# A change to a kernel

A Trainium2 kernel in raw Bass. Each change is traced through the code before it is run; then its result is given, and at the end why.

## The inputs

From the reference program:

~~~python
D_MODEL = 1024
BATCH = 1
SEQ = 256
DEPTH = 2
DEC_BATCH = 8
DEC_SEQ = 8
PAST_LEN = 2048
PAGE_SIZE = 128
GDN_HEADS = 4
GDN_DK = 128
GDN_DV = 128
CONV_W = 4
HG_HEADS = 4
HG_DK = 128
HG_DV = 128
RET_HEADS = 4
RET_DK = 128
RET_DV = 256
ROPE_BASE = 10000.0
D_FF = 4 * D_MODEL
CHUNK = 64
EPS = 1e-6
GDN_QK = GDN_HEADS * GDN_DK
GDN_V = GDN_HEADS * GDN_DV
GDN_CONV_DIM = 2 * GDN_QK + GDN_V
HG_K = HG_HEADS * HG_DK
HG_V = HG_HEADS * HG_DV
RET_K = RET_HEADS * RET_DK
RET_V = RET_HEADS * RET_DV
SPLITS = (GDN_CONV_DIM, GDN_V, GDN_HEADS, GDN_HEADS, HG_K, HG_K, HG_V, HG_V, RET_K, RET_K, RET_V, RET_V, D_MODEL, D_MODEL, D_MODEL)
N_IN = GDN_CONV_DIM + GDN_V + 2 * GDN_HEADS + 2 * HG_K + 2 * HG_V + 2 * RET_K + 2 * RET_V + 3 * D_MODEL
kernel_name = "hybrid_gdn_hgrn2_retention_decoder_step"
_drawn_inputs = setup_inputs
def setup_inputs(seed: int = 0) -> dict:
    key = jax.random.key(seed)
    ks = jax.random.split(key, 24)
    def nrm(k, shape, scale):
        return scale * jax.random.normal(k, shape, jnp.float32)
    dt = jnp.exp(jax.random.uniform(ks[9], (DEPTH, GDN_HEADS), jnp.float32, math.log(1e-3), math.log(1e-1)))
    return {
        "x_prompt": nrm(ks[0], (BATCH, SEQ, D_MODEL), 1.0),
        "x_sample": nrm(ks[1], (DEC_BATCH, DEC_SEQ, D_MODEL), 1.0),
        "state_gdn": nrm(ks[2], (DEPTH, DEC_BATCH, GDN_HEADS, GDN_DK, GDN_DV), 0.3),
        "state_gdn_conv": nrm(ks[3], (DEPTH, DEC_BATCH, CONV_W - 1, GDN_CONV_DIM), 1.0),
        "state_hgrn": nrm(ks[4], (DEPTH, DEC_BATCH, HG_HEADS, HG_DK, HG_DV), 0.3),
        "state_ret": nrm(ks[5], (DEPTH, DEC_BATCH, RET_HEADS, RET_DK, RET_DV), 1.0),
        "norm_mix": 1.0 + nrm(ks[6], (DEPTH, D_MODEL), 0.02),
        "norm_ffn": 1.0 + nrm(ks[7], (DEPTH, D_MODEL), 0.02),
        "norm_final": 1.0 + nrm(ks[8], (D_MODEL,), 0.02),
        "w_in": nrm(ks[10], (DEPTH, D_MODEL, N_IN), D_MODEL ** -0.5),
        "gdn_conv": nrm(ks[11], (DEPTH, CONV_W, GDN_CONV_DIM), 0.5),
        "gdn_a_log": jnp.log(jax.random.uniform(ks[12], (DEPTH, GDN_HEADS), jnp.float32, 1.0, 16.0)),
        "gdn_dt_bias": dt + jnp.log(-jnp.expm1(-dt)),
        "gdn_norm": 1.0 + nrm(ks[13], (DEPTH, GDN_DV), 0.02),
        "hgrn_lb": nrm(ks[14], (DEPTH, HG_K), 0.5),
        "hgrn_norm": 1.0 + nrm(ks[15], (DEPTH, HG_DV), 0.02),
        "w_br_gdn": nrm(ks[16], (DEPTH, GDN_V, D_MODEL), GDN_V ** -0.5),
        "w_br_hgrn": nrm(ks[17], (DEPTH, HG_V, D_MODEL), HG_V ** -0.5),
        "w_br_ret": nrm(ks[18], (DEPTH, RET_V, D_MODEL), RET_V ** -0.5),
        "w_out": nrm(ks[19], (DEPTH, D_MODEL, D_MODEL), D_MODEL ** -0.5),
        "w_up": nrm(ks[20], (DEPTH, D_MODEL, D_FF), D_MODEL ** -0.5),
        "w_down": nrm(ks[21], (DEPTH, D_FF, D_MODEL), D_FF ** -0.5),
    }
def setup_inputs(seed=0):
    import zlib
    import numpy as np
    out = dict(_drawn_inputs(seed))
    spreads = {}
    factors = {'norm_final': 27.067, 'gdn_norm': 52.542, 'hgrn_norm': 61.431, 'norm_ffn': 4.675}
    for name, (base, spread) in spreads.items():
        noise = np.random.default_rng([zlib.crc32(name.encode()), seed]).standard_normal(out[name].shape)
        drawn = base * np.exp(spread * noise) if base else spread * noise
        out[name] = __import__('jax').numpy.asarray(drawn.astype(out[name].dtype))
    for name, factor in factors.items():
        out[name] = (out[name] * factor).astype(out[name].dtype)
    return out
~~~

## The kernel

This version passes the check below. Parts that the changes do not touch are left out, as marked.

~~~python
import math
from contextlib import ExitStack
import numpy as np
import concourse.bass as bass
from concourse import mybir
from concourse.alu_op_type import AluOpType as ALU
ACT = mybir.ActivationFunctionType
F32 = mybir.dt.float32
U8 = mybir.dt.uint8
P = 128
DEPTH = 2
D = 1024
KT = D // P
SEQ, SB, ST = 256, 8, 8
T = SEQ + SB * ST
HEADS = 4
DV_RET = 256
# ... lines 18 to 20 left out
CHUNKS = ((0, P), (P, P), (SEQ, SB * ST))
SAMPLE = 2
HIST = 3
RAW_P = HIST + SEQ
RAW_S = HIST + ST
RAW = RAW_P + SB * RAW_S
CONV = RAW - HIST
LEVELS = (1, 2, 4, 8, 16, 32, 64)
# ... lines 29 to 40 stand in the diff
BA_COLUMN = 2048
PAR = {}
# ... lines 43 to 55 left out
def shape_constants():
# ... lines 57 to 68 left out
    half = P // 2
# ... lines 70 to 92 left out
    for lv, h in enumerate(LEVELS):
        pair = (i[:, None] // (2 * h)) == (i[None, :] // (2 * h))
        up = pair & (i[:, None] % (2 * h) < h) & (i[None, :] % (2 * h) >= h)
# ... lines 96 to 99 left out
UNITS = []
UNIT_AT = {}
# ... lines 102 to 108 left out
for _kind, _slots, _tiles in (
# ... lines 110 to 112 left out
        ("g_c", ["g_c0", "g_c1"], 4), ("gate_b", ["gate_b0", "gate_b1"], 4), ("br_b", ["br_b"], 8),
        ("gate_c", ["gate_c0", "gate_c1"], 4), ("br_c", ["br_c0", "br_c1"], 4), ("out", ["out0", "out1"], 4),
# ... lines 115 to 124 stand in the diff
TEMP_ORDER = {u: n for n, u in enumerate(TEMP_UNITS)}
SILU_NO = {u: n for n, u in enumerate(u for u in TEMP_UNITS if UNITS[u][0] in SILU_KINDS)}
ROT_NO = {u: n for n, u in enumerate(u for u in TEMP_UNITS if UNITS[u][0] not in SILU_KINDS)}
EXP_BOUND = 1e18
TABLE_SET = "natural_log_exp_and_others"
# ... lines 130 to 136 stand in the diff
    for item, w in zip(core, slack):
        out.append(item)
        sum_ += w
        upto = int(sum_ * len(units) / sum(slack) + 0.5)
        out += units[done:upto]
        done = upto
    return out + units[done:]
def levels_of(c):
    return 3 if c == SAMPLE else 7
GDN_CORE = []
for _c in range(3):
    GDN_CORE += [("g_bc", _c), ("g_gram", _c)]
    for _lv in range(1, levels_of(_c)):
# ... lines 150 to 156 stand in the diff
    for _lv in range(levels_of(_c)):
        if _lv + 1 < levels_of(_c):
# ... lines 159 to 171 stand in the diff
        out += [item] + ([("square", norm, m - 1)] if m else [])
    return out + [("square", norm, len(units) - 1), ("rms", norm)]
GDN_TAIL = [("g_s", _h) for _h in range(HEADS)]
SCHEDULE = ([("scale", 0)] + _raw[0:4] + [("conv", 0)] + _raw[4:8] + [("silu", 0), ("conv", 1)] + _raw[8:12]
            + merge([("silu", 1), ("conv", 2)] + [("l2", m) for m in range(8)] + [("silu", 2)], unit_list("f_b", "z_a"))
            + unit_list("ba") + [("ba",)]
# ... lines 178 to 186 stand in the diff
def nth(*item):
    return STAGE_NO[item] + 1
def trunk(nc, x_in, wpack, wba, par_in, nfin_in, lbd_in, const_in, mask_in, st_conv, st_gdn, st_hg, st_ret,
          y_out, o_conv, o_gdn_p, o_hg_p, o_ret_p, o_gdn_s, o_hg_s, o_ret_s):
# ... lines 191 to 206 stand in the diff
        act = arena[:, RAWN:RAWN + 12 * T].rearrange("p (m t) -> p m t", m=12)
        _o = RAWN + 12 * T
        zA = arena[:, _o:_o + 4 * T].rearrange("p (m t) -> p m t", m=4)
        _o += 4 * T
        newc = arena[:, _o:_o + 324].rearrange("p (m b t) -> p m b t", m=12, b=9)
# ... lines 212 to 229 stand in the diff
        temp = sb("temp", [P, 2, T])
        hist = temp[:, :, :].rearrange("p a t -> p (a t)")[:, 0:288]
        cst = sb("cst", [P, NCONST])
        masks = sb("masks", [P, 15, P], U8)
        parAll = sb("parAll", [P, DEPTH, NPAR])
# ... lines 235 to 241 stand in the diff
        eg = sb("eg", [P, 4, P])
        DT = sb("DT", [P, 4, P])
# ... lines 244 to 257 left out
        _tail = [arena[:, 8192 + 1024 * i:8192 + 1024 * i + 1024] for i in range(2)]
        _own = [sst[:, i].rearrange("p b v -> p (b v)") for i in range(2)]
# ... lines 260 to 265 stand in the diff
        def K(i):
            return ps[:, BANKS + i, :]
# ... lines 268 to 288 left out
        def chunk(ap, c):
            t0, n = CHUNKS[c]
# ... lines 291 to 296 left out
            return ap.rearrange("p m (b t) -> p m b t", b=SB)
        def blocks(ap, half):
# ... lines 299 to 311 stand in the diff
        wba_loaded = sem("wba_loaded")
        conv_ready = sem("conv_ready")
# ... lines 314 to 349 left out
        g_gated = sem("g_gated")
# ... lines 351 to 380 left out
        h_gated = sem("h_gated")
# ... lines 382 to 395 left out
        r_gated = sem("r_gated")
# ... lines 397 to 409 left out
        merged_added = sem("merged_added")
        hid_ready = sem("hid_ready")
        conv_out = sem("conv_out")
        gdn_out = sem("gdn_out")
# ... lines 414 to 416 left out
        ret_moved = [sem(f"ret_moved{i}") for i in range(8)]
# ... lines 418 to 426 left out
        def unit_no(u):
            return u + 1
        def bank_no(u):
            return u // BANKS + 1
        with nc.Block() as block:
            @block.sync
            def _(sp):
# ... lines 434 to 439 left out
                for s in range(AHEAD):
                    sp.dma_start(ring[:, s, :], wpack[0, s]).then_inc(slots_ahead, 16)
                sp.wait_ge(slots_ahead, 16 * AHEAD)
            @block.tensor
            def _(pe):
                pe.wait_ge(x_squared, 1)
# ... lines 446 to 449 left out
            def _(pool):
# ... lines 451 to 456 stand in the diff
                dve.wait_ge(loaded, 96)
# ... lines 458 to 473 left out
                nc.vector.tensor_tensor(llb, m, lbt[:, 8:12], ALU.subtract).then_inc(dve_seq, 1)
# ... lines 475 to 482 left out
            def _(a):
# ... lines 484 to 490 stand in the diff
                nc.scalar.activation(lbt[:, 8:12], lbt[:, 16:20], ACT.Abs).then_inc(act_seq, 1)
                a.wait_ge(act_seq, s(act_seq))
                nc.scalar.activation(lbt[:, 8:12], lbt[:, 8:12], ACT.Exp, scale=-1.0).then_inc(act_seq, 1)
# ... lines 494 to 496 left out
                nc.scalar.activation(rs[:], K(0)[:, 0:T], ACT.Ln, bias=C("eps"), scale=1.0 / D).then_inc(act_seq, 1)
# ... lines 498 to 500 left out
        def clear_semaphores():
            with nc.Block() as block:
                @block.gpsimd
                def _(pool):
# ... lines 505 to 508 left out
        with nc.Fori(0, DEPTH) as layer:
            with nc.Block() as block:
                @block.sync
# ... lines 512 to 582 stand in the diff
                            last = mm(K4(bank, rows, n_out)[:, hd, :], lhs(hd), rhs(hd), start=True, stop=True)
                        return last
                    for item in SCHEDULE:
# ... lines 586 to 588 left out
                        elif kind == "square":
                            norm, m = args
                            pe.wait_ge(x_squared, nth(*item))
# ... lines 592 to 829 left out
                def _(a):
# ... lines 831 to 837 left out
                    def rsqrt_of(out, src, scale, bias=None):
                        fn(out, src, ACT.Ln, bias=C("eps"), scale=scale).then_inc(act_seq, 1)
                        a.wait_ge(act_seq, s(act_seq))
# ... lines 841 to 847 stand in the diff
                            if m == 0:
                                a.wait_ge(unit_done, unit_no(UNIT_AT["gate_c", 7] if norm else UNIT_AT["up", 31]))
                            fn(h[:, m, :], x[:, m, :], ACT.Square).then_inc(x_squared, 1)
                        elif kind == "rms":
                            a.wait_ge(sumsq_ready, nth(*item))
                            rsqrt_of(rs[:], K(0)[:, 0:T], 1.0 / D).then_inc(rms_ready, 1)
                        elif kind == "unit":
# ... lines 855 to 861 stand in the diff
                                fn(raw[:, i, HIST:RAW_P], bank[:, 0:SEQ], ACT.Copy).then_inc(act_seq, 1)
                                a.wait_ge(act_seq, s(act_seq))
                                fn(raw[:, i, RAW_P:].rearrange("p (b t) -> p b t", b=SB)[:, :, HIST:],
                                               bank[:, SEQ:T].rearrange("p (b t) -> p b t", b=SB), ACT.Copy).then_inc(bank_read[u % BANKS], 1)
                                a.wait_ge(bank_read[u % BANKS], bank_no(u))
# ... lines 867 to 882 stand in the diff
                                    before = TEMP_UNITS[j - 2]
                                    if before in SILU_NO:
                                        a.wait_ge(bank_read[before % BANKS], bank_no(before))
                                    else:
                                        a.wait_ge(temp_used, ROT_NO[before] + 1)
                                if k in SILU_KINDS:
                                    fn(temp[:, j % 2, :], bank[:, 0:T], ACT.Exp, scale=-1.0).then_inc(temp_ready, 1)
# ... lines 890 to 1072 left out
                def _(dve):
                    v = Steps()
                    tt, ts, stt = nc.vector.tensor_tensor, nc.vector.tensor_scalar, nc.vector.scalar_tensor_tensor
                    nc.vector.tensor_copy(par[:], parAll[:, bass.ds(layer, 1), :].rearrange("p a n -> p (a n)")).then_inc(par_ready, 1)
# ... lines 1077 to 1080 left out
                        return tt(S3[:, 4:8, :], S3[:, 4:8, :], hi, ALU.add)
                    def fourb(ap):
# ... lines 1083 to 1096 stand in the diff
                            bank = ps[:, u % BANKS, :]
                            if k == "ba":
                                dve.wait_ge(unit_done, unit_no(u))
                                nc.vector.tensor_copy(bab[:, 0:2, :], bank[:, 0:16].rearrange("p (c n) -> p c n", c=2)).then_inc(dve_seq, 1)
                                dve.wait_ge(dve_seq, v(dve_seq))
                                nc.vector.tensor_copy(bab[0:64, 2, :], bank[0:64, 16:24]).then_inc(bank_read[u % BANKS], 1)
                                dve.wait_ge(bank_read[u % BANKS], bank_no(u))
                            elif k in SILU_KINDS:
# ... lines 1105 to 1113 left out
                                dst = {"z_a": zA, "z_b": zB, "q_b": qB, "g_c": gC}[k][:, i, :]
# ... lines 1115 to 1117 left out
                            elif k in ("q_c", "k_c"):
# ... lines 1119 to 1123 left out
                                dst = (qC if k == "q_c" else kC)[:, i, :]
# ... lines 1125 to 1380 left out
                        elif kind == "r_o":
# ... lines 1382 to 1385 left out
                            for hd in range(HEADS):
                                Sh = S_ret[:, hd * DV_RET:(hd + 1) * DV_RET]
                                src = K((4, 0)[hd // 2])[:, (hd % 2) * DV_RET:(hd % 2 + 1) * DV_RET]
# ... lines 1389 to 1418 left out
                def _(pool):
                    pl = Steps()
# ... lines 1421 to 1429 left out
                            .then_inc(hg_moved[i], 16)
                    def store_ret(i):
# ... lines 1432 to 1453 stand in the diff
                                pool.wait_ge(bank_read[u % BANKS], bank_no(u))
                                tt(merged[:, i, :], merged[:, i, :], gate[:, i, :], ALU.add).then_inc(merged_added, 1)
# ... lines 1456 to 1463 stand in the diff
                            if g < 2:
                                sqr = (kB, zB)[g]
                                part = act[:, 4 * g:4 * g + 4, :]
                                tt(sqr[:], part, part, ALU.mult).then_inc(l2sq_ready, 1)
                            else:
                                for b in range(9):
                                    o = SEQ if b == 0 else RAW_P + RAW_S * (b - 1) + ST
                                    nc.gpsimd.tensor_copy(newc[:, :, b, :], raw[:, :, o:o + HIST]).then_inc(pool_seq, 1)
                                    pool.wait_ge(pool_seq, pl(pool_seq))
# ... lines 1473 to 1621 left out
        with nc.Block() as block:
            @block.vector
            def _(dve):
# ... lines 1625 to 1628 left out
            def _(sp):
# ... lines 1630 to 1636 left out
def _slots(w, k_tiles):
    return w.reshape(k_tiles, P, -1).transpose(1, 0, 2).reshape(P, -1)
def kernel(**inputs):
# ... lines 1640 to 1645 left out
    def features(z):
        z = z.reshape(z.shape[:-1] + (-1, P))
# ... lines 1648 to 1667 stand in the diff
        s, e = PAR[name]
# ... lines 1669 to 1676 left out
    lb = features(a["hgrn_lb"])
# ... lines 1678 to 1684 stand in the diff
        "st_gdn": _np.ascontiguousarray(a["state_gdn"].transpose(0, 3, 2, 1, 4).reshape(DEPTH, P, 4096)),
# ... lines 1686 to 1690 left out
    args = [nc.dram_tensor("d_" + k, z.shape, _mybir.dt.from_np(z.dtype), kind="ExternalInput").ap() for k, z in arrays.items()]
# ... lines 1692 to 1703 left out
    return tuple(_np.ascontiguousarray(z) for z in out)
~~~

## The check

Each version is built for the chip and then run in the instruction-level simulator with its race detector on. The run must end, and the outputs must be finite and agree with the reference within bounds. A version can fail by a data race, a semaphore race, a deadlock, NaN or inf, wrong values, a read of memory that it has not written, or a refusal by the build. The simulator fills memory that was never written with NaN and refuses most reads of bytes that still belong to an earlier tile.

## Change 1, to the kernel above

~~~diff
--- before.py
+++ after.py
@@ -29,12 +29,15 @@
 DIAG = 7
 NEG_BIG = -1e30
 SLOT = 4096
-RING = 3
-AHEAD = 2
+PIECE = SLOT // 4
+RING = 6
+AHEAD = 4
+SPLIT_RING = 3
 SLOT_NAMES = (["q_a", "k_a", "v_a", "f_b", "z_a", "q_b", "i_b", "z_b", "gate_a0", "gate_a1", "br_a", "q_c", "k_c",
                "v_c0", "v_c1", "g_c0", "g_c1", "gate_b0", "gate_b1", "br_b", "gate_c0", "gate_c1", "br_c0", "br_c1",
                "out0", "out1"] + [f"up{i}" for i in range(8)] + [f"down{i}" for i in range(8)])
 NSLOT = len(SLOT_NAMES)
+NPIECE = 4 * NSLOT
 W_IN_COLUMN = {"q_a": 0, "k_a": 512, "v_a": 1024, "z_a": 1536, "q_b": 2056, "f_b": 2568, "i_b": 3080, "z_b": 3592,
                "q_c": 4104, "k_c": 4616, "v_c0": 5128, "v_c1": 5640, "g_c0": 6152, "g_c1": 6664,
                "gate_a0": 7176, "gate_a1": 7688, "gate_b0": 8200, "gate_b1": 8712, "gate_c0": 9224, "gate_c1": 9736}
@@ -115,10 +118,27 @@
         ("up", [f"up{i}" for i in range(8)], 4), ("down", [f"down{i}" for i in range(8)], 1)):
     _units(_kind, _slots, _tiles)
 NU = len(UNITS)
-LAST_UNIT = {}
+TOKEN_MAJOR = ("i_b", "v_c")
+PIECES_OF = {}
+PIECE_END = {}
+_parts = 0
 for _u, (_k, _s, _m, _i) in enumerate(UNITS):
-    if _s is not None:
-        LAST_UNIT[_s] = _u
+    if _s is None:
+        PIECES_OF[_u] = []
+    elif _k in TOKEN_MAJOR:
+        PIECES_OF[_u] = [4 * _s + _q for _q in ((0, 1), (2,), (3,))[_m]]
+    elif _k == "down":
+        PIECES_OF[_u] = [4 * _s + _q for _q in range(4)]
+    elif _k in ("br_a", "br_b"):
+        PIECES_OF[_u] = [4 * _s + _m // 2]
+    else:
+        PIECES_OF[_u] = [4 * _s + _m]
+    for _p in PIECES_OF[_u]:
+        if (_k == "down" or _k in TOKEN_MAJOR) and _p % 4 < 3:
+            _parts += 1
+            PIECE_END[_p] = ("part", _parts, _u)
+        else:
+            PIECE_END[_p] = ("unit", _u, _u)
 BANKS = 3
 SILU_KINDS = ("z_a", "q_b", "z_b", "g_c")
 TEMP_UNITS = [u for u, x in enumerate(UNITS) if x[0] in SILU_KINDS + ("q_c", "k_c")]
@@ -130,7 +150,7 @@
 def unit_list(*kinds):
     return [("unit", u) for u, x in enumerate(UNITS) if x[0] in kinds]
 SLACK = {"g_bc": 4.0, "g_gram": 3.0, "g_p": 0.8, "g_z": 1.2, "g_s": 0.5, "h_m": 0.7, "h_l": 0.3, "r_s": 0.5, "l2": 0.3,
-         "conv": 3.0, "silu": 3.0}
+         "conv": 3.0, "silu": 3.0, "z_split": 0.0}
 def merge(core, units):
     slack = [SLACK.get(item[0], 1.0) for item in core]
     out, done, sum_ = [], 0, 0.0
@@ -150,7 +170,7 @@
         GDN_CORE += [("g_p", _c, _lv), ("g_z", _c, _lv)]
     GDN_CORE += [("g_ks", _c)] if _c else []
     GDN_CORE += [("g_ks2", _c)] if _c == SAMPLE else []
-    GDN_CORE += [("g_v", _c), ("g_o", _c), ("g_n", _c)]
+    GDN_CORE += [("g_v", _c), ("g_o", _c), ("g_n", _c), ("z_split", "a", _c)]
 HG_CORE = []
 for _c in range(3):
     HG_CORE += [("h_e", _c), ("h_l", _c, 0), ("h_t", _c)]
@@ -159,13 +179,18 @@
             HG_CORE.append(("h_l", _c, _lv + 1))
         HG_CORE.append(("h_m", _c, _lv))
     HG_CORE += [("h_o", _c)] if _c != SAMPLE else [("h_s", h) for h in range(HEADS)]
-    HG_CORE.append(("h_n", _c))
+    HG_CORE += [("h_n", _c), ("z_split", "b", _c)]
 RET_CORE = []
 for _c in range(3):
     RET_CORE += [("r_a", _c)]
     RET_CORE += [("r_o", _c)] if _c != SAMPLE else [("r_s", p) for p in range(2 * HEADS)]
-    RET_CORE += [("r_n", _c)]
+    RET_CORE += [("r_n", _c)] + ([("z_split", "c", i) for i in range(3)] if _c == SAMPLE else [])
 _raw = unit_list("raw")
+def one_behind(units, kind):
+    out = []
+    for m, item in enumerate(units):
+        out += [item] + ([(kind, m - 1)] if m else [])
+    return out + [(kind, len(units) - 1)]
 def with_squares(units, norm):
     out = []
     for m, item in enumerate(units):
@@ -178,9 +203,23 @@
             + merge(GDN_CORE, unit_list("q_b", "i_b", "z_b", "gate_a"))
             + [("h_f",)] + GDN_TAIL + unit_list("br_a")
             + merge(HG_CORE, unit_list("q_c", "k_c", "v_c", "g_c", "gate_b")) + unit_list("br_b")
-            + merge(RET_CORE, unit_list("gate_c")) + unit_list("br_c")
+            + merge(RET_CORE, unit_list("gate_c")) + one_behind(unit_list("br_c"), "m_split")
             + with_squares(unit_list("out"), 1) + [("scale", 1)]
-            + unit_list("up") + with_squares(unit_list("down"), 0))
+            + one_behind(unit_list("up"), "hid_split") + with_squares(unit_list("down"), 0))
+def with_splits(schedule):
+    before, after = {}, {}
+    for p in range(SPLIT_RING, NPIECE):
+        kind, _, u = PIECE_END[p - SPLIT_RING]
+        part_of_down = kind == "part" and UNITS[u][0] == "down"
+        (before if part_of_down else after).setdefault(u, []).append(("split", p))
+    out = [("split", 0)]
+    for item in schedule:
+        u = item[1] if item[0] == "unit" else None
+        out += before.get(u, []) + [item] + after.get(u, [])
+        if item == ("scale", 0):
+            out += [("split", p) for p in range(1, SPLIT_RING)]
+    return out
+SCHEDULE = with_splits(SCHEDULE)
 STAGE_NO = {}
 for _item in SCHEDULE:
     STAGE_NO[_item] = sum(1 for x in STAGE_NO if x[0] == _item[0])
@@ -191,16 +230,26 @@
     with ExitStack() as ctx:
         def sb(name, shape, dt=F32):
             return ctx.enter_context(nc.sbuf_tensor(name, shape, dt))
+        single_pass = {}
+        def sb_split(name, shape):
+            at = (nc.sbuf_base + 31) // 32 * 32
+            z = sb(name, shape)
+            single_pass[name] = nc.alloc_sbuf_tensor_at(name + "_r32", shape, mybir.dt.float32r, offset=at)
+            return z
         all_sems = []
         def sem(name):
             s = ctx.enter_context(nc.semaphore(name))
             all_sems.append(s)
             return s
-        ring = sb("ring", [P, RING, SLOT])
+        ring = sb_split("ring", [P, RING, PIECE])
+        w_high = sb_split("w_high", [P, SPLIT_RING, PIECE])
         x = sb("x", [P, KT, T])
-        h = sb("h", [P, KT, T])
+        h_pad = sb_split("h_low", [P, KT * T + 64])
+        h = h_pad[:, 0:KT * T].rearrange("p (m t) -> p m t", m=KT)
+        h_high_pad = sb_split("h_high", [P, KT * T + 64])
+        h_high = h_high_pad[:, 0:KT * T].rearrange("p (m t) -> p m t", m=KT)
         HID = 32 * T
-        arena = sb("arena", [P, HID])
+        arena = sb_split("arena", [P, HID])
         hid = arena[:, 0:32 * T].rearrange("p (m t) -> p m t", m=32)
         RAWN = 12 * RAW
         raw = arena[:, 0:RAWN].rearrange("p (m t) -> p m t", m=12)
@@ -212,18 +261,20 @@
         gstate = arena[:, 0:4096].rearrange("p (h b v) -> p h b v", h=4, b=8)
         qC = arena[:, 0:4 * T].rearrange("p (m t) -> p m t", m=4)
         kC = arena[:, 4 * T:8 * T].rearrange("p (m t) -> p m t", m=4)
+        gC_high = arena[:, 0:8 * T].rearrange("p (m t) -> p m t", m=8)
+        zA_high = act[:, 8:12, :]
         gC = arena[:, 8 * T:16 * T].rearrange("p (m t) -> p m t", m=8)
         vC = arena[:, 16 * T:16 * T + 3072].rearrange("p (c v) -> p c v", c=3)
-        merged = sb("merged", [P, KT, T])
-        gate = sb("gate", [P, KT, T])
+        merged = sb_split("merged", [P, KT, T])
+        gate = sb_split("gate", [P, KT, T])
         mflat = merged[:, :, :].rearrange("p m t -> p (m t)")
         gflat = gate[:, :, :].rearrange("p m t -> p (m t)")
         CV = gflat[:, 0:4 * CONV].rearrange("p (m t) -> p m t", m=4)
         CE = mflat[:, 0:4 * CONV].rearrange("p (m t) -> p m t", m=4)
-        fB = sb("fB", [P, 4, T])
-        qB = sb("qB", [P, 4, T])
-        kB = sb("kB", [P, 4, T])
-        zB = sb("zB", [P, 4, T])
+        fB = sb_split("fB", [P, 4, T])
+        qB = sb_split("qB", [P, 4, T])
+        kB = sb_split("kB", [P, 4, T])
+        zB = sb_split("zB", [P, 4, T])
         iB = sb("iB", [P, 3, 512])
         t1, t2 = act[:, 0:4, :], act[:, 4:8, :]
         l2buf = lambda m: (kB, zB)[m // 4][:, m % 4, :]
@@ -235,7 +286,8 @@
         par = sb("par", [P, NPAR])
         nfin = sb("nfin", [P, KT])
         lb2 = sb("lb2", [P, DEPTH, HEADS])
-        wbaT = sb("wbaT", [P, 64])
+        wbaT = sb_split("wbaT", [P, 64])
+        wba_high = sb_split("wba_high", [P, 64])
         lbt = temp[:, 0, :]
         small = sb("small", [P, 160])
         rs = sb("rs", [P, T])
@@ -260,6 +312,12 @@
         _after = [z[:, :, :].rearrange("p m t -> p (m t)")[:, 0:1024] for z in (qB, kB, fB, zB)]
         hg_piece = _own + _tail
         ret_piece = _tail + _own + _after
+        _hid_high = [(0, gate), (8, merged), (16, qB), (20, kB), (24, fB), (28, zB)]
+        def hid_high(i):
+            start, z = [x for x in _hid_high if x[0] <= i][-1]
+            return z[:, i - start, :]
+        def r32(ap):
+            return bass.AP(single_pass[ap.tensor.name], ap.offset, ap.ap)
         def by_seq(piece):
             return piece.rearrange("p (b v) -> p b v", b=SB)
         ps = ctx.enter_context(nc.psum_tensor("ps", [P, 8, 512], F32))
@@ -299,13 +357,19 @@
             return ap.rearrange("p h (k t) -> p h k t", t=2 * half)
         loaded = sem("inputs_loaded")
         slot_in = [sem(f"slot{i}_loaded") for i in range(RING)]
+        w_high_ready, w_split = sem("w_high_ready"), sem("w_split")
+        piece_used = sem("piece_used")
         unit_done = sem("unit_done")
         bank_read = [sem(f"bank{i}_read") for i in range(BANKS)]
         act_seq, dve_seq, pool_seq = sem("act_seq"), sem("dve_seq"), sem("pool_seq")
         x_squared = sem("x_squared")
         sumsq_ready = sem("sumsq_ready")
         rms_ready = sem("rms_ready")
-        h_ready = sem("h_ready")
+        h_scaled, h_high_ready, h_ready = sem("h_scaled"), sem("h_high_ready"), sem("h_ready")
+        z_high_ready, z_split = sem("z_high_ready"), sem("z_split")
+        merged_high_ready, merged_ready = sem("merged_high_ready"), sem("merged_ready")
+        hid_squared, hid_high_ready = sem("hid_squared"), sem("hid_high_ready")
+        wba_high_ready, wba_ready = sem("wba_high_ready"), sem("wba_ready")
         hist_loaded = sem("hist_loaded")
         hist_placed = sem("hist_placed")
         par_ready = sem("par_ready")
@@ -451,6 +515,9 @@
                 pl = Steps()
                 nc.gpsimd.memset(small[:], 0.0).then_inc(pool_seq, 1)
                 pool.wait_ge(pool_seq, pl(pool_seq))
+                for z in (h_pad, h_high_pad):
+                    nc.gpsimd.memset(z[:, KT * T:], 0.0).then_inc(pool_seq, 1)
+                    pool.wait_ge(pool_seq, pl(pool_seq))
             @block.vector
             def _(dve):
                 v = Steps()
@@ -484,7 +551,7 @@
                 s = Steps()
                 a.preload_act_table_set(TABLE_SET)
                 a.wait_ge(loaded, 96)
-                nc.scalar.activation(h[:], x[:], ACT.Square).then_inc(x_squared, 1)
+                nc.scalar.activation(h, x[:], ACT.Square).then_inc(x_squared, 1)
                 a.wait_ge(f_temp2, 1)
                 nc.scalar.activation(lbt[:, 4:8], lbt[:, 16:20], ACT.Exp).then_inc(act_seq, 1)
                 a.wait_ge(act_seq, s(act_seq))
@@ -512,71 +579,100 @@
                 def _(sp):
                     sp.dma_start(wbaT[:], wba[bass.ds(layer, 1)].rearrange("a p n -> (a p) n")) \
                         .then_inc(wba_loaded, 16)
-                    for s in range(AHEAD, NSLOT):
+                    for s in range(AHEAD, NPIECE):
                         if s >= RING:
-                            sp.wait_ge(unit_done, LAST_UNIT[s - RING] + 1)
+                            end, number, _ = PIECE_END[s - RING]
+                            if end == "unit":
+                                sp.wait_ge(unit_done, unit_no(number))
+                            else:
+                                sp.wait_ge(piece_used, number)
                         sp.dma_start(ring[:, s % RING, :], wpack[bass.ds(layer, 1), s].rearrange("a p n -> (a p) n")) \
                             .then_inc(slot_in[s % RING], 16)
                     for s in range(AHEAD):
-                        sp.wait_ge(unit_done, LAST_UNIT[NSLOT + s - RING] + 1)
+                        end, number, _ = PIECE_END[NPIECE + s - RING]
+                        if end == "unit":
+                            sp.wait_ge(unit_done, unit_no(number))
+                        else:
+                            sp.wait_ge(piece_used, number)
                         sp.dma_start(ring[:, s, :], wpack[bass.ds(DEPTH - 1 - layer, 1), s].rearrange("a p n -> (a p) n")) \
                             .then_inc(slots_ahead, 16)
                     sp.wait_ge(slots_ahead, 16 * AHEAD)
                 @block.tensor
                 def _(pe):
                     mm = nc.tensor.matmul
+                    def product(out, w, x_, start, stop):
+                        mm(out, r32(w[0]), r32(x_[0]), start=start, stop=False)
+                        mm(out, r32(w[0]), r32(x_[1]), start=False, stop=False)
+                        return mm(out, r32(w[1]), r32(x_[0]), start=False, stop=stop)
+                    def parts(p):
+                        return (w_high[:, p % SPLIT_RING, :],
+                                ring[:, p % RING, :])
+                    def tokens(kt, t0):
+                        return (h_high_pad[:, kt * T + t0:kt * T + t0 + P], h_pad[:, kt * T + t0:kt * T + t0 + P])
                     def unit(u):
                         kind, slot, m, k = UNITS[u]
                         bank = ps[:, u % BANKS, :]
+                        if kind in TOKEN_MAJOR:
+                            if m == 0:
+                                for w in range(u, u + BANKS):
+                                    pe.wait_ge(bank_read[w % BANKS], w // BANKS)
+                            for p in PIECES_OF[u]:
+                                pe.wait_ge(w_split, p + 1)
+                                wp = [z.rearrange("p (k n) -> p k n", k=2) for z in parts(p)]
+                                for c, (t0, n) in enumerate(CHUNKS):
+                                    for q in range(2):
+                                        kt = 2 * (p % 4) + q
+                                        last = product(ps[:, (u - m + c) % BANKS, :], tokens(kt, t0), [z[:, q, :] for z in wp],
+                                                       kt == 0, kt == KT - 1)
+                                    if p % 4 == 3:
+                                        last.then_inc(unit_done, 1)
+                                if p % 4 < 3:
+                                    last.then_inc(piece_used, 1)
+                            return
                         if u >= BANKS:
                             pe.wait_ge(bank_read[u % BANKS], u // BANKS)
-                        if slot is not None:
-                            if slot >= AHEAD:
-                                pe.wait_ge(slot_in[slot % RING], 16 * (slot // RING + (slot % RING >= AHEAD)))
-                            w = ring[:, slot % RING, :]
                         if kind == "ba":
-                            pe.wait_ge(wba_loaded, 16)
-                            wb = wbaT[:].rearrange("p (k n) -> p k n", k=KT)
+                            pe.wait_ge(wba_ready, 1)
+                            wb = [z[:].rearrange("p (k n) -> p k n", k=KT) for z in (wba_high, wbaT)]
                             for c, (t0, n) in enumerate(CHUNKS):
                                 for kt in range(KT):
-                                    last = mm(bank[0:n, 8 * c:8 * c + 8], h[:, kt, t0:t0 + n], wb[:, kt, :],
-                                              start=(kt == 0), stop=(kt == KT - 1))
+                                    last = product(bank[:, 8 * c:8 * c + 8], tokens(kt, t0), [z[:, kt, :] for z in wb],
+                                                   kt == 0, kt == KT - 1)
                             last.then_inc(unit_done, 1)
                             return
-                        if kind in ("i_b", "v_c"):
-                            t0, n = CHUNKS[m]
-                            w3 = w.rearrange("p (k n) -> p k n", k=KT)
-                            for kt in range(KT):
-                                last = mm(bank[0:n, :], h[:, kt, t0:t0 + n], w3[:, kt, :],
-                                          start=(kt == 0), stop=(kt == KT - 1))
-                            last.then_inc(unit_done, 1)
-                            return
-                        nk, src = KT, h
+                        src_high, src_low = h_high, h
                         if kind == "br_a":
-                            nk, src = 4, zA
-                            pe.wait_ge(g_gated, 3)
+                            src_high, src_low = zA_high, zA
+                            pe.wait_ge(z_split, 3)
                         elif kind == "br_b":
-                            nk, src = 4, zB
-                            pe.wait_ge(h_gated, 3)
+                            src_high, src_low = fB, zB
+                            pe.wait_ge(z_split, 6)
                         elif kind == "br_c":
-                            src = gC
-                            pe.wait_ge(r_gated, 3)
-                        elif kind == "out":
-                            src = merged
-                            pe.wait_ge(merged_added, 2 * KT)
-                        elif kind == "down":
-                            nk, src = 32, hid
-                            pe.wait_ge(hid_ready, 32)
-                        elif kind == "up":
-                            ready = KT
-                        else:
-                            ready = 0
-                        w3 = w.rearrange("p (k n) -> p k n", k=nk)
-                        for kt in range(nk):
-                            if src is h:
-                                pe.wait_ge(h_ready, ready + kt + 1)
-                            last = mm(bank[:, 0:T], w3[:, kt, m * P:(m + 1) * P], src[:, kt, :],
-                                      start=(kt == 0), stop=(kt == nk - 1))
+                            src_high, src_low = gC_high, gC
+                            pe.wait_ge(z_split, 9)
+                        per_piece = 4 if kind in ("br_a", "br_b") else 8
+                        for j, p in enumerate(PIECES_OF[u]):
+                            pe.wait_ge(w_split, p + 1)
+                            start = PIECE // 2 * (m % 2) if per_piece == 4 else 0
+                            wp = [z[:, start:start + per_piece * P].rearrange("p (k n) -> p k n", k=per_piece) for z in parts(p)]
+                            for q in range(per_piece):
+                                kt = 8 * j + q
+                                if kind == "out":
+                                    pe.wait_ge(merged_ready, kt + 1)
+                                elif kind == "down":
+                                    pe.wait_ge(hid_ready, kt + 1)
+                                elif src_low is h:
+                                    pe.wait_ge(h_ready, (KT if kind == "up" else 0) + kt + 1)
+                                if kind == "out":
+                                    act_parts = (gate[:, kt, :], merged[:, kt, :])
+                                elif kind == "down":
+                                    act_parts = (hid_high(kt), hid[:, kt, :])
+                                else:
+                                    act_parts = (src_high[:, kt, :], src_low[:, kt, :])
+                                last = product(bank[:, 0:T], [z[:, q, :] for z in wp], act_parts, kt == 0,
+                                               j == len(PIECES_OF[u]) - 1 and q == per_piece - 1)
+                            if j < len(PIECES_OF[u]) - 1:
+                                last.then_inc(piece_used, 1)
                         last.then_inc(unit_done, 1)
                     def four(bank, n_out, lhs, rhs, rows):
                         for hd in range(HEADS):
@@ -841,7 +937,49 @@
                         return fn(out, out, ACT.Exp, scale=-0.5, bias=C("zero") if bias is None else bias)
                     for item in SCHEDULE:
                         kind, args = item[0], item[1:]
-                        if kind == "square":
+                        if kind == "split":
+                            p = args[0]
+                            place = p % RING
+                            if p >= AHEAD:
+                                a.wait_ge(slot_in[place], 16 * (p // RING + (place >= AHEAD)))
+                            if p >= SPLIT_RING:
+                                end, number, _ = PIECE_END[p - SPLIT_RING]
+                                if end == "unit":
+                                    a.wait_ge(unit_done, unit_no(number))
+                                else:
+                                    a.wait_ge(piece_used, number)
+                            w = ring[:, place, :]
+                            fn(r32(w_high[:, p % SPLIT_RING, :]), w, ACT.Copy).then_inc(w_high_ready, 1)
+                        elif kind == "scale":
+                            if args[0] == 1:
+                                a.wait_ge(unit_done, unit_no(UNIT_AT["gate_c", 7]))
+                            for kt in range(KT):
+                                a.wait_ge(h_scaled, KT * args[0] + kt + 1)
+                                fn(r32(h_high[:, kt, :]), h[:, kt, :], ACT.Copy).then_inc(h_high_ready, 1)
+                            if args[0] == 0:
+                                a.wait_ge(wba_loaded, 16)
+                                fn(r32(wba_high[:]), wbaT[:], ACT.Copy).then_inc(wba_high_ready, 1)
+                        elif kind == "z_split":
+                            br, c = args
+                            t0, n = CHUNKS[c]
+                            if br == "a":
+                                a.wait_ge(g_gated, c + 1)
+                            elif br == "b":
+                                a.wait_ge(h_gated, c + 1)
+                            else:
+                                a.wait_ge(r_gated, c + 1)
+                            z, z_high = {"a": (zA, zA_high), "b": (zB, fB), "c": (gC, gC_high)}[br]
+                            fn(r32(z_high[:, :, t0:t0 + n]), z[:, :, t0:t0 + n], ACT.Copy).then_inc(z_high_ready, 1)
+                        elif kind == "m_split":
+                            a.wait_ge(merged_added, KT + args[0] + 1)
+                            fn(r32(gate[:, args[0], :]), merged[:, args[0], :], ACT.Copy).then_inc(merged_high_ready, 1)
+                        elif kind == "hid_split":
+                            i = args[0]
+                            a.wait_ge(hid_squared, i + 1)
+                            if i >= 16 and i % 4 == 0:
+                                a.wait_ge(ret_moved[4 + (i - 16) // 4], 32)
+                            fn(r32(hid_high(i)), hid[:, i, :], ACT.Copy).then_inc(hid_high_ready, 1)
+                        elif kind == "square":
                             norm, m = args
                             u = UNIT_AT["out" if norm else "down", m]
                             a.wait_ge(bank_read[u % BANKS], bank_no(u))
@@ -855,7 +993,7 @@
                             u = args[0]
                             k, slot, m, i = UNITS[u]
                             bank = ps[:, u % BANKS, :]
-                            if k in ("raw", "f_b", "i_b", "v_c", "gate_a", "gate_b", "gate_c", "up", "q_c", "k_c") \
+                            if k in ("raw", "f_b", "gate_a", "gate_b", "gate_c", "up", "q_c", "k_c") \
                                     or k in SILU_KINDS:
                                 a.wait_ge(unit_done, unit_no(u))
                             if k == "raw":
@@ -867,16 +1005,16 @@
                             elif k == "f_b":
                                 fn(fB[:, i, :], bank[:, 0:T], ACT.Copy).then_inc(bank_read[u % BANKS], 1)
                                 a.wait_ge(bank_read[u % BANKS], bank_no(u))
-                            elif k == "i_b":
-                                n = CHUNKS[m][1]
-                                fn(iB[0:n, m, :], bank[0:n, :], ACT.Copy).then_inc(bank_read[u % BANKS], 1)
-                                a.wait_ge(bank_read[u % BANKS], bank_no(u))
-                            elif k == "v_c":
-                                n, half = CHUNKS[m][1], i // 3
-                                a.wait_ge(unit_done, unit_no(UNIT_AT["br_a", 7]))
-                                a.wait_ge(gdn_out, 32)
-                                fn(vC[0:n, m, 512 * half:512 * half + 512], bank[0:n, :], ACT.Copy).then_inc(bank_read[u % BANKS], 1)
-                                a.wait_ge(bank_read[u % BANKS], bank_no(u))
+                            elif k in TOKEN_MAJOR and m == 2:
+                                if k == "v_c":
+                                    a.wait_ge(gdn_out, 32)
+                                half = i // 3
+                                for c, (t0, n) in enumerate(CHUNKS):
+                                    w = u - 2 + c
+                                    a.wait_ge(unit_done, unit_no(w))
+                                    dst = iB[0:n, c, :] if k == "i_b" else vC[0:n, c, 512 * half:512 * half + 512]
+                                    fn(dst, ps[0:n, w % BANKS, :], ACT.Copy).then_inc(bank_read[w % BANKS], 1)
+                                    a.wait_ge(bank_read[w % BANKS], bank_no(w))
                             elif k in SILU_KINDS or k in ("q_c", "k_c"):
                                 j = TEMP_ORDER[u]
                                 if j >= 2:
@@ -1083,14 +1221,26 @@
                         return ap.rearrange("p (b v) -> p b v", b=4)
                     for item in SCHEDULE:
                         kind, args = item[0], item[1:]
-                        if kind == "scale":
+                        if kind == "split":
+                            p = args[0]
+                            dve.wait_ge(w_high_ready, p + 1)
+                            w = ring[:, p % RING, :]
+                            tt(r32(w), w, w_high[:, p % SPLIT_RING, :], ALU.subtract).then_inc(w_split, 1)
+                        elif kind == "hid_split":
+                            i = args[0]
+                            dve.wait_ge(hid_high_ready, i + 1)
+                            tt(r32(hid[:, i, :]), hid[:, i, :], hid_high(i), ALU.subtract).then_inc(hid_ready, 1)
+                        elif kind == "scale":
                             norm = args[0]
                             if norm:
                                 dve.wait_ge(rms_ready, 1)
                                 dve.wait_ge(sumsq_ready, 1)
                             for kt in range(KT):
                                 stt(h[:, kt, :], x[:, kt, :], Q("nf" if norm else "nm", kt), rs[:], ALU.mult, ALU.mult) \
-                                    .then_inc(h_ready, 1)
+                                    .then_inc(h_scaled, 1)
+                            if norm == 0:
+                                dve.wait_ge(wba_high_ready, 1)
+                                tt(r32(wbaT[:]), wbaT[:], wba_high[:], ALU.subtract).then_inc(wba_ready, 1)
                         elif kind == "unit":
                             u = args[0]
                             k, slot, m, i = UNITS[u]
@@ -1432,22 +1582,39 @@
                         pool.wait_ge(r_sst, i + 1)
                         pool.dma_start(o_ret_s[bass.ds(layer, 1), i].rearrange("a p n -> (a p) n"), ret_piece[i]) \
                             .then_inc(ret_moved[i], 16)
+                    def fill_history():
+                        nc.gpsimd.memset(raw[:, :, 0:HIST], 0.0).then_inc(hist_placed, 1)
+                        pool.wait_ge(hist_placed, pl(hist_placed))
+                        pool.wait_ge(hist_loaded, 16)
+                        for b in range(SB):
+                            o = RAW_P + RAW_S * b
+                            last = nc.gpsimd.tensor_copy(raw[:, :, o:o + HIST],
+                                                         hist.rearrange("p (m b t) -> p m b t", m=12, b=SB)[:, :, b, :])
+                            if b < SB - 1:
+                                last.then_inc(pool_seq, 1)
+                                pool.wait_ge(pool_seq, pl(pool_seq))
+                        last.then_inc(hist_placed, 1)
+                        pool.wait_ge(hist_placed, pl(hist_placed))
                     pool.dma_start(hist, per_layer(st_conv)).then_inc(hist_loaded, 16)
-                    nc.gpsimd.memset(raw[:, :, 0:HIST], 0.0).then_inc(hist_placed, 1)
-                    pool.wait_ge(hist_placed, pl(hist_placed))
-                    pool.wait_ge(hist_loaded, 16)
-                    for b in range(SB):
-                        o = RAW_P + RAW_S * b
-                        last = nc.gpsimd.tensor_copy(raw[:, :, o:o + HIST],
-                                                     hist.rearrange("p (m b t) -> p m b t", m=12, b=SB)[:, :, b, :])
-                        if b < SB - 1:
-                            last.then_inc(pool_seq, 1)
-                            pool.wait_ge(pool_seq, pl(pool_seq))
-                    last.then_inc(hist_placed, 1)
-                    pool.wait_ge(hist_placed, pl(hist_placed))
                     for item in SCHEDULE:
                         kind, args = item[0], item[1:]
-                        if kind == "unit":
+                        if kind == "scale":
+                            for kt in range(KT):
+                                pool.wait_ge(h_high_ready, KT * args[0] + kt + 1)
+                                tt(r32(h[:, kt, :]), h[:, kt, :], h_high[:, kt, :], ALU.subtract).then_inc(h_ready, 1)
+                            if args[0] == 0:
+                                fill_history()
+                        elif kind == "z_split":
+                            br, c = args
+                            t0, n = CHUNKS[c]
+                            z, z_high = {"a": (zA, zA_high), "b": (zB, fB), "c": (gC, gC_high)}[br]
+                            pool.wait_ge(z_high_ready, "abc".index(br) * 3 + c + 1)
+                            tt(r32(z[:, :, t0:t0 + n]), z[:, :, t0:t0 + n], z_high[:, :, t0:t0 + n], ALU.subtract).then_inc(z_split, 1)
+                        elif kind == "m_split":
+                            i = args[0]
+                            pool.wait_ge(merged_high_ready, i + 1)
+                            tt(r32(merged[:, i, :]), merged[:, i, :], gate[:, i, :], ALU.subtract).then_inc(merged_ready, 1)
+                        elif kind == "unit":
                             u = args[0]
                             k, slot, m, i = UNITS[u]
                             if k in ("br_b", "br_c"):
@@ -1456,8 +1623,7 @@
                                 pool.wait_ge(merged_added, pl(merged_added))
                             elif k == "up":
                                 pool.wait_ge(bank_read[u % BANKS], bank_no(u))
-                                tt(hid[:, i, :], hid[:, i, :], hid[:, i, :], ALU.mult).then_inc(hid_ready, 1)
-                                pool.wait_ge(hid_ready, pl(hid_ready))
+                                tt(hid[:, i, :], hid[:, i, :], hid[:, i, :], ALU.mult).then_inc(hid_squared, 1)
                         elif kind == "silu":
                             g = args[0]
                             pool.wait_ge(silu_ready, g + 1)
@@ -1648,20 +1814,23 @@
         return _np.moveaxis(z, -1, 0)
     x = _np.concatenate([a["x_prompt"].reshape(SEQ, D), a["x_sample"].reshape(SB * ST, D)])
     pack = _np.empty((DEPTH, NSLOT, P, SLOT), f)
+    def by_tile(z, n):
+        return _slots(z, n).reshape(P, n, -1, P).transpose(0, 2, 1, 3).reshape(P, SLOT)
     for l in range(DEPTH):
         for s, name in enumerate(SLOT_NAMES):
             if name in W_IN_COLUMN:
                 c = W_IN_COLUMN[name]
-                pack[l, s] = _slots(a["w_in"][l][:, c:c + 512], 8)
+                w = a["w_in"][l][:, c:c + 512]
+                pack[l, s] = _slots(w, 8) if name in ("i_b", "v_c0", "v_c1") else by_tile(w, 8)
             elif name in ("br_a", "br_b"):
-                pack[l, s] = _slots(a["w_br_gdn" if name == "br_a" else "w_br_hgrn"][l], 4)
+                pack[l, s] = by_tile(a["w_br_gdn" if name == "br_a" else "w_br_hgrn"][l], 4)
             elif name.startswith("down"):
                 i = int(name[4:])
                 pack[l, s] = _slots(a["w_down"][l][:, P * i:P * i + P], 32)
             else:
                 i = int(name[-1])
                 w = {"b": "w_br_ret", "o": "w_out", "u": "w_up"}[name[0]]
-                pack[l, s] = _slots(a[w][l][:, 512 * i:512 * i + 512], 8)
+                pack[l, s] = by_tile(a[w][l][:, 512 * i:512 * i + 512], 8)
     wba = _np.stack([_slots(a["w_in"][l][:, BA_COLUMN:BA_COLUMN + 8], 8) for l in range(DEPTH)])
     par = _np.zeros((P, DEPTH, NPAR), f)
     def put(name, z):
@@ -1678,7 +1847,7 @@
     const, mask = shape_constants()
     arrays = {
         "x_in": _np.ascontiguousarray(x.T.reshape(KT, P, T).transpose(1, 0, 2)),
-        "wpack": pack, "wba": wba, "par": par, "nfin": _np.ascontiguousarray(features(a["norm_final"])),
+        "wpack": _np.ascontiguousarray(pack.reshape(DEPTH, NSLOT, P, 4, PIECE).transpose(0, 1, 3, 2, 4)).reshape(DEPTH, NPIECE, P, PIECE), "wba": wba, "par": par, "nfin": _np.ascontiguousarray(features(a["norm_final"])),
         "lb": _np.ascontiguousarray(lb), "const_in": const, "mask_in": mask,
         "st_conv": _np.ascontiguousarray(
             a["state_gdn_conv"].reshape(DEPTH, SB, HIST, 12, P).transpose(0, 4, 3, 1, 2).reshape(DEPTH, P, 288)),
~~~

### Trace

1. Hunks in order.
- Constants and units: 6 ring slots of 1024 columns, `AHEAD` 4, `NPIECE` = 4·42 = 168, tables `PIECES_OF` and `PIECE_END`.
- Schedule: `z_split`, `m_split`, `hid_split` and `split` items.
- Buffers: float32r aliases, `w_high`, `h_high`, `wba_high`, 64-column pads, `gC_high` (arena 0:2560), `zA_high` (act rows 8 to 11), `hid_high`.
- Semaphores for each high/low pair, plus `piece_used`; pad memsets.
- SP: loads by piece. PE: three-pass `product`; token-major units run three banks at once.
- ACT makes high parts; DVE and Pool subtract; `fill_history` moves after scale 0.
- Host: `by_tile` packing.

2. Do the ring counts work? Piece 4: place 4, wait 16·(0+1)=16, its first in-loop load. Piece 6: place 0, 16·(1+0)=16, first in-loop load of place 0. Piece 10: place 4, 32. Piece 167: place 5, 16·(27+1)=448, the 28th load there. SP reloads after `PIECE_END[s - RING]`; the closing loop waits on pieces 162 to 165, which are the last users of places 0 to 3 because 168 is a multiple of 6. The counts agree.

3. Can `split` deadlock? Split p waits for piece p-3. For an ordinary unit, the item sits after the unit that ends p-3, so the next unit's piece was split two pieces earlier. A down unit needs 4s to 4s+3; split 4s+3 waits `piece_used` of 4s, which PE raises midway through the unit, and the item is placed before the unit on ACT and DVE. So is the split for 4s+4 and 4s+5; 4s+6 follows the unit. Token-major m=0 uses pieces 0 and 1, and the splits of 3 and 4 follow item m=0, where ACT has no copy to make. Every wait points to something reachable. `_parts` numbers pieces in the order in which PE increments `piece_used`.

4. `w_high` reuse: ACT rewrites place p%3 after PE finished p-3, and PE had waited `w_split`, so the DVE read is over too. DVE writes `ring` in place after `w_high_ready`, so the ACT read of it is over. Ordered.

5. Token-major unit. At m=0 PE waits all three banks with `w // BANKS`; those are the previous occupants, evacuated by earlier items. Each bank holds one open group; start occurs only at `kt == 0` in the first product, stop at kt 7. Core stages between m=0 and m=2 use `BANKS + i`, other banks. `unit_done` rises three times during piece 3, in unit order; ACT at m=2 waits `unit_no(w)` for each and raises `bank_read` for each. The dropped wait on br_a 7 is covered, since a v_c number is larger than br_a's.

6. Sample chunk: `tokens(kt, 256)` reads 128 columns, 64 of them from the next kt. At kt=7 it ends at 2240+256+128=2624, exactly 2560+64. Who writes the last 64? The first block's Pool memsets on both buffers, each waited on. Earlier raw units waited `h_ready` to 8, so the neighbour columns are ready. Rows 64 to 127 of the result are never copied out (`0:n`). In `ba`, three groups share a bank but run one after another; the PSUM page of the Trainium skill says a first matmul clears bits and not data, so finished columns survive.

7. Packing. `by_tile(w, 8)` gives tile m at columns 1024m, in order k then n, matching `PIECES_OF` 4s+m. For br_a and br_b a tile is 512 columns, so piece 4s+m//2 and start 512·(m%2). Down is 32 k-blocks of 128, eight per piece. Token-major is two blocks of 512 per piece. All views agree.

8. h pair. DVE raises `h_scaled`, ACT copies to `h_high`, Pool subtracts and raises `h_ready`. Scale 1 overwrites `h_high`: ACT waits gate_c 7, the last reader. DVE overwrites `h` after `sumsq_ready`. `wbaT` goes through `wba_loaded`, `wba_high_ready`, `wba_ready`. Closed on both norms.

9. Does `zA_high` hit live data? `RAWN`=12·347=4164; act rows 8 to 11 lie at 6724 to 8004, chunk c only, written after `g_gated` c+1, when that chunk's v has fed its output. vC (5120 to 8192) overlaps it, but is written after br_a, per step 5. `gC_high` covers qC and kC, written only after the sample chunk's `r_n`, following all r_a and r_s. `fB` for chunk c is replaced after `h_gated` c+1. The lines that load later state pieces into `fB` are left out; Pool's br_b unit waits `bank_read`, so loads issued at RET items follow the br_b reads, but the printed lines do not show where they are issued.

10. merged and gate. br_c unit i on Pool adds, then waits `merged_added`; `m_split` i waits KT+i+1, so gate[i] is no longer needed when ACT overwrites it. Pool then subtracts in place and raises `merged_ready`; out waits kt+1. `one_behind` emits item 7 at the end, before out.

11. hid. Pool squares and raises `hid_squared`; its own wait is gone. Does anything on Pool read that row next? No: the next instruction takes another row, and readers go through ACT's wait and DVE's `hid_high_ready`. `hid_high`: gate and merged are free because `square` 1,7 waits out 7's `bank_read`. For i=16, 20, 24, 28 ACT waits `ret_moved` 4 to 7, matching `_after` order qB, kB, fB, zB. The count 32 implies a load and a store of 16 each; the store is printed.

12. `fill_history` now waits behind the h subtraction. Does temp get overwritten early? The first ACT temp write is a z_a unit, after `silu` 0 on ACT, hence after the first conv, which needs the history. Pool depends only on ACT and DVE scale items and on its own history load, so no cycle.

13. Space: the ring falls from 49152 to 24576 bytes; added are 12288 (`w_high`), 10240+512 (`h_high` with pads) and 256. The total falls. Aliases take the aligned base before allocation. Pool operands are all SBUF; matmul operands are float32r on both sides.

14. The riskiest access is the high part of zB placed in `fB`, later a retention state buffer; Pool's in-order `bank_read` wait at br_b is the line that supports it. No printed line yields a fault, and the three-product split keeps precision. The forecast is a pass, with doubt left for hidden loads and builder rules on float32r.

Verdict before the run: it passes the check (chance of passing: 73 in 100).

### Result

The version read memory that it had not written, or went out of bounds.

~~~text
RuntimeError: Attempt to read data for sbuf tensor w_high (id: 8) accessed memory that's potentially conflicting with
  - w_high_r32_50 (line 237, 
~~~

## Trying a fix

The message, cut after "(line 237, ", refuses a read through `w_high`, id 8, because its bytes belong to `w_high_r32_50`; line 237 is where `sb_split` allocates the alias. ACT's `split` fills the bytes through `r32(w_high[...])`, and DVE then reads plain `w_high[...]`. The two handles overlap but are separate tensors, and the last writer owns the bytes. The DVE subtraction set it off. A repair must read each byte through the handle that wrote it last. The same slip stands in the subtractions that read `wba_high`, `h_high`, `z_high`, `gate` and `hid_high(i)`. It stands reversed in the pads, which `memset` writes plainly and `tokens` reads through `r32`. Mending the reads keeps the float32r writes that PE needs; the pads get an in-place copy through `r32`. Operands freshly written plainly stay plain.

~~~diff
--- before.py
+++ after.py
@@ -519,4 +519,6 @@
                     nc.gpsimd.memset(z[:, KT * T:], 0.0).then_inc(pool_seq, 1)
                     pool.wait_ge(pool_seq, pl(pool_seq))
+                    nc.gpsimd.tensor_copy(r32(z[:, KT * T:]), z[:, KT * T:]).then_inc(pool_seq, 1)
+                    pool.wait_ge(pool_seq, pl(pool_seq))
             @block.vector
             def _(dve):
@@ -1226,9 +1228,9 @@
                             dve.wait_ge(w_high_ready, p + 1)
                             w = ring[:, p % RING, :]
-                            tt(r32(w), w, w_high[:, p % SPLIT_RING, :], ALU.subtract).then_inc(w_split, 1)
+                            tt(r32(w), w, r32(w_high[:, p % SPLIT_RING, :]), ALU.subtract).then_inc(w_split, 1)
                         elif kind == "hid_split":
                             i = args[0]
                             dve.wait_ge(hid_high_ready, i + 1)
-                            tt(r32(hid[:, i, :]), hid[:, i, :], hid_high(i), ALU.subtract).then_inc(hid_ready, 1)
+                            tt(r32(hid[:, i, :]), hid[:, i, :], r32(hid_high(i)), ALU.subtract).then_inc(hid_ready, 1)
                         elif kind == "scale":
                             norm = args[0]
@@ -1241,5 +1243,5 @@
                             if norm == 0:
                                 dve.wait_ge(wba_high_ready, 1)
-                                tt(r32(wbaT[:]), wbaT[:], wba_high[:], ALU.subtract).then_inc(wba_ready, 1)
+                                tt(r32(wbaT[:]), wbaT[:], r32(wba_high[:]), ALU.subtract).then_inc(wba_ready, 1)
                         elif kind == "unit":
                             u = args[0]
@@ -1602,5 +1604,5 @@
                             for kt in range(KT):
                                 pool.wait_ge(h_high_ready, KT * args[0] + kt + 1)
-                                tt(r32(h[:, kt, :]), h[:, kt, :], h_high[:, kt, :], ALU.subtract).then_inc(h_ready, 1)
+                                tt(r32(h[:, kt, :]), h[:, kt, :], r32(h_high[:, kt, :]), ALU.subtract).then_inc(h_ready, 1)
                             if args[0] == 0:
                                 fill_history()
@@ -1610,9 +1612,9 @@
                             z, z_high = {"a": (zA, zA_high), "b": (zB, fB), "c": (gC, gC_high)}[br]
                             pool.wait_ge(z_high_ready, "abc".index(br) * 3 + c + 1)
-                            tt(r32(z[:, :, t0:t0 + n]), z[:, :, t0:t0 + n], z_high[:, :, t0:t0 + n], ALU.subtract).then_inc(z_split, 1)
+                            tt(r32(z[:, :, t0:t0 + n]), z[:, :, t0:t0 + n], r32(z_high[:, :, t0:t0 + n]), ALU.subtract).then_inc(z_split, 1)
                         elif kind == "m_split":
                             i = args[0]
                             pool.wait_ge(merged_high_ready, i + 1)
-                            tt(r32(merged[:, i, :]), merged[:, i, :], gate[:, i, :], ALU.subtract).then_inc(merged_ready, 1)
+                            tt(r32(merged[:, i, :]), merged[:, i, :], r32(gate[:, i, :]), ALU.subtract).then_inc(merged_ready, 1)
                         elif kind == "unit":
                             u = args[0]
~~~

After the patch every printed read of a split buffer goes through the handle of its last write, and the pads too pass to the alias before PE reads them. No space is added, and the two extra `pool_seq` steps are counted by `pl`. Two risks remain: whether `tensor_tensor` takes a float32 and a float32r input together, and whether a left-out line reads a split buffer or orders `fB` wrongly. The first fault stopped the run early, so a second one may follow. Chance of passing: 62 in 100.

The patched version passed the check.

The run confirms that matching each read to the handle of the last write clears the refusal, and that `tensor_tensor` takes float32 and float32r inputs together; it was not run on a chip. The subtractions cover the same bytes in the same order, so the patch only quiets the check. The pads cost two more waited Pool copies. No run tested the pad hunk or any one subtraction alone.

## Why change 1 failed

The rule that decides the case is that, in most reads, a byte has to be read through the tensor that wrote it last, even where two tensors share an address. It comes from the check's text, which refuses most reads of bytes that still belong to an earlier tile, and from the refusal itself. The printed lines before the change lay no second tensor over a buffer's bytes: the views of `arena`, `hid` or `zA` for instance, all kept the name of that one tensor. `w_high`, `h_high` and `wba_high` are new, and each came with an alias.

Only the checker objects. The SBUF page of the Trainium skill says an operand is one start address with step and count pairs, so no name reaches the chip, and the semaphores already ordered these accesses.

The trace in hindsight. Step 4 is where the reported fault was missed. The order that it found holds, "DVE writes `ring` in place after `w_high_ready`" included, but it closed on order alone, as if a written address were readable under either tensor. Step 6 asked who writes the last 64 columns and accepted the pad memsets without asking under which name they write and `product` reads. Steps 8, 10 and 11 passed the like reads of `h_high`, `wba_high`, `gate` and `hid_high(i)`. Step 9 asked only whether the bytes of `zA_high`, `gC_high` and `fB` were free. Step 13 looked at the aliases only for alignment, space and dtype.

The printed code showed it: `r32` builds its access pattern on `single_pass[ap.tensor.name]`, another tensor. Setting the write `r32(w_high[...])` beside the read `w_high[...]` was enough. Step 14 therefore named the wrong access as the riskiest, and its "No printed line yields a fault" was false. The ring, packing and space counts of steps 2, 7 and 13 recount correctly, as does the pad's end at 2624 in step 6.

To carry over. Where a change lays a second tensor over a buffer's bytes to give them another dtype, list for each byte the tensor named by its last write and by each read; a semaphore between them does not satisfy this checker if the names differ.
